# A change to a kernel

A Trainium2 kernel in Tile for eight cores. Each change is traced through the code before it is run; then its result is given, and at the end why.

## The inputs

From the reference program:

~~~python
D_MODEL = 1024
BATCH = 1
SEQ = 2048
DEPTH = 1
SSM_WIDTH = 512
SSM_GROUP = 16
SSM_GROUPS = SSM_WIDTH // SSM_GROUP
SSM_STATE = 64
ATT_HEADS = 8
ATT_HEAD_DIM = 64
ATT_WIDTH = ATT_HEADS * ATT_HEAD_DIM
KV_LATENT = 128
IDX_HEADS = 4
IDX_HEAD_DIM = 64
TOPK_MAX = 256
Q_BLOCK = 128
FFN_HIDDEN = ((-(-8 * D_MODEL // 3) + 255) // 256) * 256
IN_SIZES = (SSM_WIDTH, ATT_WIDTH, KV_LATENT, IDX_HEADS * IDX_HEAD_DIM, IDX_HEAD_DIM, IDX_HEADS, D_MODEL, D_MODEL)
D_IN = sum(IN_SIZES)
EPS = 1e-6
kernel_name = "hybrid_s5_dsa_swiglu_adaln"
~~~

The reference program's inputs, by name, type and shape, before any split over the cores:

~~~text
x: bfloat16 [1, 2048, 1024]
c: bfloat16 [1, 1024]
w_mod: bfloat16 [1, 1024, 6144]
b_mod: bfloat16 [1, 6144]
norm1_g: bfloat16 [1, 1024]
w_in: bfloat16 [1, 1024, 3524]
ssm_a_re: bfloat16 [1, 32, 64]
ssm_a_im: bfloat16 [1, 32, 64]
ssm_log_dt: bfloat16 [1, 32]
ssm_b_re: bfloat16 [1, 32, 64, 16]
ssm_b_im: bfloat16 [1, 32, 64, 16]
ssm_c_re: bfloat16 [1, 32, 16, 64]
ssm_c_im: bfloat16 [1, 32, 16, 64]
ssm_d: bfloat16 [1, 512]
w_ssm_glu: bfloat16 [1, 512, 2048]
b_ssm_glu: bfloat16 [1, 2048]
kv_norm_g: bfloat16 [1, 128]
idx_k_norm_g: bfloat16 [1, 64]
w_uk: bfloat16 [1, 128, 8, 64]
w_uv: bfloat16 [1, 128, 8, 64]
w_attn_proj: bfloat16 [1, 512, 1024]
w_out: bfloat16 [1, 1024, 1024]
norm2_g: bfloat16 [1, 1024]
w_ffn_gate: bfloat16 [1, 1024, 2816]
w_ffn_up: bfloat16 [1, 1024, 2816]
w_ffn_down: bfloat16 [1, 2816, 1024]
final_g: bfloat16 [1024]
~~~

## The kernel

This version passes the check below. Parts that the changes do not touch are left out, as marked.

~~~python
import math
import numpy as np
import concourse.bass as bass
from concourse import mybir
F32 = mybir.dt.float32
BF16 = mybir.dt.bfloat16
F16 = mybir.dt.float16
ACT = mybir.ActivationFunctionType
OP = mybir.AluOpType
AX = mybir.AxisListType
CORES = ("core_a", "core_b", "hbm")
GROUPS = [list(range(8))]
EPS = 1e-6
NEG = -1.0e30
MAGIC = 12582912.0
TWO_PI = 2.0 * math.pi
D, HID, TOPK = 1024, 2816, 256
C_XS, C_Q, C_IX, C_GA = 0, 512, 1024, 1476
N_IX = 452
SPAN = 2.0 ** 13
DELTA = SPAN * 2.0 ** -31
QS = 256.0
NEG_S = -3.0 * SPAN
NIT = 16
NST = 8
NITA = 15
RING = 6
def input_shard_spec():
    return {
        "w_mod": (None, None, CORES),
        "b_mod": (None, CORES),
    }
def kernel(tc, ins, outs):
    nc = tc.nc
    out = outs[0]
    vec, act, pool, pe, sp = nc.vector, nc.scalar, nc.gpsimd, nc.tensor, nc.sync
    import contextlib
    st = contextlib.ExitStack()
    with st:
# ... lines 40 to 46 left out
        def newpool(name):
            phase.close()
            return phase.enter_context(tc.sbuf_pool(name=name, bufs=1, reuse_waits="tile"))
        er = newpool("er")
        ps = st.enter_context(tc.psum_pool(name="ps", bufs=4))
        pl = st.enter_context(tc.psum_pool(name="pl", bufs=2))
        def T(shape, dt, name, p=cst, **kw):
            return p.tile(list(shape), dt, name=name, **kw)
        def mmps(name="mm"):
            return ps.tile([128, 512], F32, name=name, tag="mm")
        def allgather(dst, src, stream=None):
            with tc.collective(replica_groups=GROUPS, shared_outs=[dst], sems=1, stream=stream) as cc:
                (r,) = cc.sems
                n = len(src.shape) - 1
                f = " ".join("abcd"[:n])
                inc = cc.remote_dma_broadcast_einops(dst, src, remote_sem=r, repeat=f"R p {f} -> S p R {f}")
                cc.wait_inc(r, inc, acquire=[dst])
        def alltoall(dst, src, stream=None):
            with tc.collective(replica_groups=GROUPS, shared_outs=[dst], sems=1, stream=stream) as cc:
                (r,) = cc.sems
                inc = cc.remote_dma_broadcast_einops(
                    dst, src, remote_sem=r, rearrange="R (S c) f -> S (R c) f", sizes={"S": 8, "R": 8})
                cc.wait_inc(r, inc, acquire=[dst])
        ET = mybir.EngineType
# ... lines 71 to 85 left out
        def wview(name, c0=None, c1=None):
            v = ins[name][0]
            if c0 is not None:
                v = v[:, c0:c1]
            return v.rearrange("(k p) n -> p k n", p=128)
# ... lines 91 to 94 left out
        pool.affine_select(out=idf[:], in_=idf[:], compare_op=OP.not_equal, fill=1.0, base=0,
                           pattern=[[-1, 128]], channel_multiplier=1)
        mhalf = T([128, 8], F32, "mhalf")
        pool.memset(mhalf[:], -0.5)
        ddB = T([128, 8, 256], F32, "ddB", er)
        pool.iota(ddB[:], pattern=[[1, 8], [8, 256]], base=-1024, channel_multiplier=-8,
# ... lines 101 to 107 left out
        def bcast(ap_1d, n, name):
            t = T([128, n], BF16, name)
            pool.dma_start(t[:], ap_1d.unsqueeze(0).broadcast_to([128, n]))
            return t
# ... lines 112 to 116 left out
        vec.memset(ones_f[:], 1.0)
        idh = T([128, 128], F16, "idh")
        vec.tensor_copy(idh[:], idf[:])
        ones_h = T([128, 128], F16, "ones_h")
        vec.memset(ones_h[:], 1.0)
        def rsqrt_pool(dst, src, w):
            pool.tensor_tensor(out=dst, in0=src, in1=mhalf[:, 0:w], op=OP.pow)
        tp = ps.tile([128, 512], BF16, name="tp", tag="mm")
        pe.transpose(tp[:, 0:8], crw[:, :], idb[0:8, 0:8])
# ... lines 126 to 129 left out
        vec.tensor_tensor(out=cond2[:, :, 1], in0=condf[:], in1=cond2[:, :, 0], op=OP.subtract)
# ... lines 131 to 152 left out
        for kh in range(2):
            pm = pl.tile([128, 1024], F32, name="pm", tag="pb")
# ... lines 155 to 159 left out
        tp2 = ps.tile([128, 512], BF16, name="tp2", tag="mm")
# ... lines 161 to 167 left out
        vec.tensor_tensor(out=m6[:, 1], in0=m6[:, 0], in1=pms[1], op=OP.add)
        vec.tensor_tensor(out=mod6[:], in0=m6[:, 1, :, 0], in1=pvec[:, 24:30], op=OP.add)
        vec.tensor_tensor(out=mod6[:], in0=mod6[:], in1=m6[:, 1, :, 1], op=OP.add)
# ... lines 171 to 173 left out
        sq = [T([128, D], BF16, f"sq{t}", er) for t in range(2)]
        act.activation(sq[0][:], x_sb[:, 0, :], ACT.Square, accum_out=ssv[:, 0:1])
        act.activation(sq[1][:], x_sb[:, 1, :], ACT.Square, accum_out=ssv[:, 1:2])
        vec.tensor_scalar(ssv[:], ssv[:], 1.0 / D, EPS, op0=OP.mult, op1=OP.add)
        rs1 = T([128, 2], F32, "rs1")
# ... lines 179 to 182 left out
        def wtile(name, shape, view, after=None):
            t = T(shape, BF16, name, ring, tag="w", bufs=RING)
            if after is not None:
                vec.tensor_copy(t[:, 0, 0:1], after)
            sp.dma_start(t[:], view)
            return t
        pidg = pool.partition_id()
        def mine(name, pat):
            v = ins[name][0].rearrange("(g s) " + pat + " -> s g " + pat, s=8)
            return v[bass.ds(pidg, 1)].rearrange("o g " + pat + " -> (o g) " + pat)
# ... lines 193 to 215 left out
        vec.scalar_tensor_tensor(out=a1[:], in0=scale1, scalar=1.0, in1=pvec[:, 8:16], op0=OP.add, op1=OP.mult)
        gkm = T([128, 1], F32, "gkm")
        vec.tensor_reduce(out=gkm[:], in_=gk[:], axis=AX.X, op=OP.max, apply_absolute_value=True)
        uh = T([128, 8, 256], BF16, "uh", big)
        ul = T([128, 8, 256], BF16, "ul", er)
        pts_ = [pl.tile([128, 1024], F32, name="pix", tag="pb") for _ in range(2)]
        trs = {}
        def xtrans(k):
            tx = mmps("tx")
            for k2 in range(2):
                for t in range(2):
                    pe.transpose(tx[:, 256 * k2 + 128 * t:256 * k2 + 128 * t + 128], xn[:, t, 128 * (k + k2):128 * (k + k2) + 128], idf[:])
                trs[k + k2] = tx[:, 256 * k2:256 * k2 + 256]
        def proj(k):
            for t in range(2):
                for i, u in enumerate((uh, ul)):
                    pe.matmul(pts_[t][:, 0:N_IX], lhsT=u[:, k, 128 * t:128 * t + 128], rhs=wix[:, k, :],
                              start=(k == 0 and i == 0), stop=(k == 7 and i == 1))
        for k in range(0, 8, 2):
            xtrans(k)
        for k in range(8):
            ut = T([128, 256], F32, "ut", wk, tag="ut", bufs=3)
            act.activation(ut[:], trs[k], ACT.Identity, scale=a1[:, k:k + 1], bias=shift1[:, k:k + 1])
            vec.tensor_copy(uh[:, k, :], ut[:])
            vec.tensor_tensor(out=ul[:, k, :], in0=ut[:], in1=uh[:, k, :], op=OP.subtract)
# ... lines 241 to 250 left out
        svt = ps.tile([128, 512], BF16, name="svt", tag="mm")
        pe.transpose(svt[:, 0:12], rws[:, :], idb[0:12, 0:12])
        act.copy(svec[:], svt[:, 0:12])
        act.activation(dtv[:], ldt[:], ACT.Exp)
        kts = T([128, 256], F16, "kts", er)
        kvs = T([128, 512], F16, "kvs", er)
        st2 = T([128, 2, 2], F32, "st2")
        jq = T([128, 192], BF16, "jq")
        for t in range(2):
            act.activation(jq[:, 0:128], pts_[t][:, 0:128], ACT.Square, scale=128.0 ** -0.5, accum_out=st2[:, t, 0:1])
            act.activation(jq[:, 128:192], pts_[t][:, 384:448], ACT.Square, scale=0.125, accum_out=st2[:, t, 1:2])
        vec.tensor_scalar(st2[:], st2[:], EPS, None, op0=OP.add)
        r2_ = T([128, 2, 2], F32, "r2_")
        rsqrt_pool(r2_[:].rearrange("p a b -> p (a b)"), st2[:].rearrange("p a b -> p (a b)"), 4)
        s8 = T([128, 2, 4], F32, "s8")
        for t in range(2):
            for h in range(4):
                act.activation(jq[:, 0:64], pts_[t][:, 128 + 64 * h:192 + 64 * h], ACT.Square, accum_out=s8[:, t, h:h + 1])
        vec.tensor_scalar(s8[:], s8[:], 1e-30, None, op0=OP.add)
        r8 = T([128, 2, 4], F32, "r8")
        rsqrt_pool(r8[:].rearrange("p a b -> p (a b)"), s8[:].rearrange("p a b -> p (a b)"), 8)
        kth = ps.tile([128, 1024], F16, name="kth", tag="mm")
        for t in range(2):
# ... lines 274 to 277 left out
            vec.tensor_tensor(out=kc[:, 64:128], in0=kn[:], in1=kc[:, 0:64], op=OP.subtract)
            pe.transpose(kth[:, 128 * t:128 * t + 128], kc[:], idh[:])
        act.copy(kts[:], kth[:, 0:256])
        KT = T([128, 8, 256], F16, "KT", big, tag="KT")
# ... lines 282 to 284 left out
        cth = ps.tile([128, 1024], F16, name="cth", tag="mm")
        for t in range(2):
            pe.transpose(cth[:, 128 * t:128 * t + 128], kvs[:, 256 + 128 * t:384 + 128 * t], idh[:])
        act.copy(kvs[:, 0:256], cth[:, 0:256])
        kv = T([128, 8, 512], F16, "kv", big)
# ... lines 290 to 293 left out
        def xs_gen():
            for gp in range(2):
                px = mmps("px")
                for g2 in range(2):
                    g = 2 * gp + g2
                    for k in range(8):
                        pe.matmul(px[:, 256 * g2:256 * g2 + 256], lhsT=wxs[:, k, 128 * g:128 * g + 128], rhs=uh[:, k, :], start=(k == 0), stop=(k == 7))
                        if k % 2:
                            yield
                act.copy(xst[:, 2 * gp:2 * gp + 2, :].rearrange("p a b -> p (a b)"), px[:])
# ... lines 304 to 307 left out
        def q_ops(t):
# ... lines 309 to 313 left out
            def f3():
                vec.tensor_tensor(out=qlo[:], in0=qnb, in1=qh[:], op=OP.subtract)
                th = ps.tile([128, 1024], F16, name="thq", tag="mm")
                for h in range(4):
                    pe.transpose(th[:, 128 * h:128 * h + 128], qh[:, h].rearrange("p a b -> p (a b)"), idh[:])
                act.copy(qhT[:, :, 128 * t:128 * t + 128], th[:, 0:512].rearrange("p (h q) -> p h q", h=4))
                for h in range(4):
                    pe.transpose(th[:, 512 + 128 * h:640 + 128 * h], qlo[:, h].rearrange("p a b -> p (a b)"), idh[:])
                act.copy(qlT[:, :, 128 * t:128 * t + 128], th[:, 512:1024].rearrange("p (h q) -> p h q", h=4))
            return [lambda: vec.scalar_tensor_tensor(out=qn[:], in0=pts_[t][:, 128:384].rearrange("p (h d) -> p h d", d=64), scalar=QS,
# ... lines 324 to 333 left out
        vec.tensor_tensor(out=wa[:], in0=s8[:], in1=r8[:], op=OP.mult)
# ... lines 335 to 338 left out
        vec.tensor_reduce(out=wsum[:], in_=wa[:], axis=AX.X, op=OP.add, apply_absolute_value=True)
# ... lines 340 to 350 left out
        vec.scalar_tensor_tensor(out=a2[:], in0=scale2, scalar=1.0, in1=pvec[:, 16:24], op0=OP.add, op1=OP.mult)
# ... lines 352 to 361 left out
        def low_edge():
            vec.tensor_scalar(wn[:], wrow[:], 0.0, None, op0=OP.min)
            vec.tensor_reduce(out=lo[:], in_=wn[:], axis=AX.X, op=OP.add)
            vec.tensor_scalar(lo[:], lo[:], gkm[:, 0:1], 8.02 * QS, op0=OP.mult, op1=OP.mult)
            vec.tensor_scalar(L0[:], lo[:], -(2.0 ** -10) * SPAN, None, op0=OP.add)
        md = newpool("md")
        def pt_(name, shape=(128, 4)):
            return T(list(shape), F32, name, md)
        def ptt(o, a, b, op):
            pool.tensor_tensor(out=o, in0=a, in1=b, op=op)
        def pts(o, a, s1, s2, o1, o2=None):
            if o2 is None:
                pool.tensor_scalar(o, a, s1, None, op0=o1)
            else:
                pool.tensor_scalar(o, a, s1, s2, op0=o1, op1=o2)
# ... lines 377 to 397 left out
        NP = 9
# ... lines 399 to 403 left out
        def outer(o, v, w):
            ptt(o, v.unsqueeze(1).broadcast_to([128, 4, NP]), w.unsqueeze(2).broadcast_to([128, 4, NP]), OP.mult)
# ... lines 406 to 445 left out
        def tables():
            act.activation(mg[:], mg[:], ACT.Exp)
            act.activation(trg[:].rearrange("p a g n -> p (a g n)"), angf, ACT.Sin, scale=TWO_PI)
            act.activation(lb[:], lba[:], ACT.Sin, scale=TWO_PI)
# ... lines 450 to 452 left out
        def ctab(i):
            tcp = ps.tile([128, 512], BF16, name="tcp", tag="mm")
            pe.transpose(tcp[:, 0:64], crow[:, i].rearrange("p a b -> p (a b)"), idb[0:64, 0:64])
            act.copy(crt[:, i].rearrange("p g c -> p (g c)"), tcp[:, 0:64])
            act.mul(crn[:, i].rearrange("p g c -> p (g c)"), tcp[:, 0:64], -1.0)
# ... lines 458 to 467 left out
        score(1, 12, 16)
        accs = [a[:].rearrange("p r j -> p (r j)") for a in (accA, accB)]
        cst_t = lng
        jkA = T([128, 1024], BF16, "jkA", md, tag="rl", bufs=3)
        def tiny(name, w=1):
            return T([128, w], F32, name, sml, tag=name, bufs=2)
        def countA(neg_thr, name):
            c = tiny(name)
            act.activation(jkA[:], accs[0], ACT.Sign, bias=neg_thr, accum_out=c[:])
            return c
        csA = [countA(nedge[:, e:e + 1], f"pc{e}") for e in range(2)]
        act.activation(lng[:, 0], lng[:, 1], ACT.Identity, bias=actc[:, 0:1])
        lnrs = {}
        for hf in (0, 1):
            lnrs[hf] = T([128, 4, 256], F32, f"lnr{hf}", md, tag=("lnr", "Ep")[hf])
            act.activation(lnrs[hf][:], lng[:, hf], ACT.Identity, bias=actc[:, 1:2])
            act.activation(lnrs[hf][:], lnrs[hf][:], ACT.Identity, bias=actc[:, 2:3])
        for hf in range(2):
            ptt(trg[:, 2 * hf:2 * hf + 2], trg[:, 2 * hf:2 * hf + 2], mg[:, hf].unsqueeze(1).broadcast_to([128, 2, 4, NP]), OP.mult)
# ... lines 487 to 507 left out
        def bc16(a):
            return a.unsqueeze(2).broadcast_to([128, 4, 16])
# ... lines 510 to 518 left out
        WET = T([128, 4, 8, 16], BF16, "WET", md)
        WSWT = T([128, 4, 8, 16], BF16, "WSWT", md)
        WY = T([128, 4, 9, 16], BF16, "WY", md)
        WY2 = T([128, 4, 9, 16], BF16, "WY2", md)
        def pair(dst, n, terms, op):
            os_ = []
            for q, (kd, coef) in enumerate(terms):
                o = T([128, 4, 9, 16], F32, f"pr{q}", md, tag=f"pr{q}")
                ptt(o[:, :, 0:n, :], coef.unsqueeze(2).broadcast_to([128, 4, n, 16]),
                    trg[:, kd, :, 0:n].unsqueeze(3).broadcast_to([128, 4, n, 16]), OP.mult)
                os_.append(o[:, :, 0:n, :])
            ptt(dst[:], os_[0], os_[1], op)
        pair(WET, 8, ((0, bbr[:]), (1, bbi[:])), OP.subtract)
        X = T([128, 4, 256], BF16, "X", big, tag="X")
# ... lines 533 to 537 left out
        def f_cst():
            act.activation(cst_t[:], lng[:], ACT.Sin, scale=TWO_PI)
# ... lines 540 to 543 left out
        def countB(thr, name):
            c = tiny(name)
            vec.tensor_scalar(j16, y16, thr, None, op0=OP.is_ge, op1=OP.add, accum_out=c[:])
            return c
        wukT = T([128, 4, 128], BF16, "wukT", md, tag="dgd")
# ... lines 549 to 551 left out
        def f_wuk():
            tw = ps.tile([128, 512], BF16, name="tw", tag="mm")
            for hp in range(4):
                pe.transpose(tw[:, 128 * hp:128 * hp + 128], wuk[:, 128 * hp:128 * hp + 128], idb[:])
            act.copy(wukT[:].rearrange("p a b -> p (a b)"), tw[:])
        def f_q(gp):
            pq = mmps("pq")
            for g2 in range(2):
                hp = 2 * gp + g2
                for k in range(8):
                    pe.matmul(pq[:, 256 * g2:256 * g2 + 256], lhsT=wq[:, k, 128 * hp:128 * hp + 128], rhs=uh[:, k, :],
                              start=(k == 0), stop=(k == 7))
            act.copy(qT[:, 2 * gp:2 * gp + 2, :].rearrange("p a b -> p (a b)"), pq[:])
        def f_ql(h2, hh):
            pa = mmps("pqa")
            for i in range(2):
                hp = 2 * hh + i
                pe.matmul(pa[:, 256 * i:256 * i + 256], lhsT=wukT[64 * h2:64 * h2 + 64, hp, :],
                          rhs=qT[64 * h2:64 * h2 + 64, hp, :], start=True, stop=True)
            act.mul(qlv[:, 2 * hh:2 * hh + 2, h2, :], pa[:].rearrange("p (a j) -> p a j", a=2), 0.125)
        sga = T([128, 8, 256], BF16, "sga", big, tag="qhl")
        sgb = T([128, 8, 256], BF16, "sgb", big)
        def f_gate(i, fp):
            dst = (sga, sgb)[i // 2]
            pg = mmps("pg")
            for f2 in range(2):
                for k in range(8):
                    c0 = 128 * (2 * fp + f2)
                    pe.matmul(pg[:, 256 * f2:256 * f2 + 256], lhsT=wg[i][:, k, c0:c0 + 128], rhs=uh[:, k, :],
                              start=(k == 0), stop=(k == 7))
            f0 = 4 * (i % 2) + 2 * fp
            act.activation(dst[:, f0:f0 + 2, :].rearrange("p a b -> p (a b)"), pg[:], ACT.Sigmoid)
        gbc = T([128, 3, D], BF16, "gbc", big)
        mrow = T([24, 128], BF16, "mrow")
        def f_row():
            tpm = ps.tile([128, 512], BF16, name="tpm", tag="mm")
            pe.transpose(tpm[0:24, 0:128], m24[:], idb[:])
            act.copy(mrow[:], tpm[0:24, 0:128])
        def f_gbc(i, q):
            pb_ = mmps("pbc")
            for k in range(4):
                pe.matmul(pb_[:, 128 * k:128 * k + 128],
                          lhsT=idb[0:24, 8 * i + 4 * q + k:8 * i + 4 * q + k + 1].broadcast_to([24, 128]),
                          rhs=mrow[:], start=True, stop=True)
            act.copy(gbc[:, i, 512 * q:512 * q + 512], pb_[:])
        wes = {}
        def f_we(src, nm):
            dst = T([128, 4, 128], BF16, nm, md, tag="wsw" if nm == "WSW" else nm)
            wes[nm] = dst
            tt_ = ps.tile([128, 512], BF16, name="tt_", tag="mm")
            for g in range(4):
                pe.transpose(tt_[:, 128 * g:128 * g + 128], src[:, g].rearrange("p l c -> p (l c)"), idb[:])
            act.copy(dst[:].rearrange("p g m -> p (g m)"), tt_[:])
        ss = {}
        WT = T([128, 4, 128], BF16, "WT", md)
        def f_toep():
            fpad = T([128, 4, 240], BF16, "fpad", md)
            ypad = T([128, 4, 256], BF16, "ypad", md)
            ss["pads"] = (fpad, ypad)
            pair(WY2, 9, ((3, crn[:, 0]), (2, crn[:, 1])), OP.add)
            pool.memset(fpad[:], 0.0)
            pool.memset(ypad[:], 0.0)
            ss["dgd"] = dgd = T([128, 4, 128], BF16, "dgd", md, tag="dgd")
            for g in range(4):
                pts(dgd[:, g, :], idf[:], svec[:, 8 + g:9 + g], None, OP.mult)
            pool.tensor_copy(fpad[:, :, 112:128], WET[:, :, 7, :])
            pool.tensor_copy(ypad[:, :, 128:256], WY[:, :, 0:8, :].rearrange("p g l c -> p g (l c)"))
        def f_ptz():
            (fpad, ypad), dgd = ss["pads"], ss["dgd"]
            ptz = pl.tile([128, 1024], F32, name="ptz", tag="pb")
            for g in range(4):
                for l in range(8):
                    pe.matmul(ptz[:, 128 * g:128 * g + 128], lhsT=fpad[:, g, 112 - 16 * l:240 - 16 * l],
                              rhs=ypad[:, g, 128 - 16 * l:256 - 16 * l], start=(l == 0), stop=False)
                pe.matmul(ptz[:, 128 * g:128 * g + 128], lhsT=idb[:], rhs=dgd[:, g, :], start=False, stop=True)
            act.copy(WT[:].rearrange("p g m -> p (g m)"), ptz[:, 0:512])
        def f_ep(gp):
            if gp == 0:
                ss["Ep"] = T([128, 4, 256], F32, "Ep", md, tag="Ep")
                ss["Zs"] = T([128, 4, 256], F32, "Zs", md, tag="lnr")
                pool.memset(ss["Zs"][:, :, 0:1], 0.0)
            pe1, pe2 = mmps("pe1"), mmps("pe2")
            for g2 in range(2):
                g = 2 * gp + g2
                pe.matmul(pe1[:, 256 * g2:256 * g2 + 256], lhsT=wes["WE"][:, g, :], rhs=X[:, g, :], start=True, stop=True)
                pe.matmul(pe2[:, 256 * g2:256 * g2 + 256], lhsT=wes["WSW"][:, g, :], rhs=X[:, g, :], start=True, stop=True)
            sl = slice(2 * gp, 2 * gp + 2)
            t1 = T([128, 512], F32, "t1", md, tag="rl", bufs=3)
            ev = ss["Ep"][:, sl].rearrange("p a b -> p (a b)")
            vec.tensor_tensor(out=ev, in0=pe1[:], in1=CTt[:, sl].rearrange("p a b -> p (a b)"), op=OP.mult)
            vec.tensor_tensor(out=t1[:], in0=pe2[:], in1=STt[:, sl].rearrange("p a b -> p (a b)"), op=OP.mult)
            ptt(ev, ev, t1[:], OP.add)
        def f_zs(gp):
            Ep, Zs = ss["Ep"], ss["Zs"]
            for g in (2 * gp, 2 * gp + 1):
                vec.tensor_tensor_scan(out=Zs[:, g, 1:256], data0=m8[:, g:g + 1].broadcast_to([128, 255]), data1=Ep[:, g, 0:255],
                                       initial=0.0, op0=OP.mult, op1=OP.add)
            if gp == 0:
                ss["zc"] = T([128, 4, 256], BF16, "zc", md, tag="zc")
                ss["zsn"] = T([128, 4, 256], BF16, "zsn", md, tag="zsn")
                pool.memset(ss["zc"][:, :, 0:1], 0.0)
                pool.memset(ss["zsn"][:, :, 0:1], 0.0)
            sl = slice(2 * gp, 2 * gp + 2)
            ptt(ss["zc"][:, sl, 1:256], Zs[:, sl, 1:256], CTt[:, sl, 0:255], OP.mult)
            ptt(ss["zsn"][:, sl, 1:256], Zs[:, sl, 1:256], STt[:, sl, 0:255], OP.mult)
        gy = T([128, 4, 256], BF16, "gy", big, tag="xst")
        def f_y(gp):
            py = mmps("py")
            for g2 in range(2):
                g = 2 * gp + g2
                o = py[:, 256 * g2:256 * g2 + 256]
                pe.matmul(o, lhsT=WT[:, g, :], rhs=X[:, g, :], start=True, stop=False)
                pe.matmul(o, lhsT=WY[:, g, 1:9, :].rearrange("p l c -> p (l c)"), rhs=ss["zc"][:, g, :], start=False, stop=False)
                pe.matmul(o, lhsT=WY2[:, g, 1:9, :].rearrange("p l c -> p (l c)"), rhs=ss["zsn"][:, g, :], start=False, stop=True)
            act.activation(gy[:, 2 * gp:2 * gp + 2, :].rearrange("p a b -> p (a b)"), py[:], ACT.Gelu_apprx_tanh)
        from functools import partial as P_
        fill = {0: [f_wuk, P_(f_q, 0)], 1: [P_(f_q, 1)], 2: [P_(f_we, WET, "WE"), P_(f_ql, 0, 0)],
                3: [P_(f_we, WSWT, "WSW"), P_(f_ql, 0, 1)], 4: [P_(f_ql, 1, 0), f_cst], 5: [P_(f_ep, 0), P_(f_ql, 1, 1)],
                6: [P_(f_ep, 1), f_toep], 7: [P_(f_gate, 0, 0)], 8: [P_(f_zs, 0), P_(f_gate, 0, 1)], 9: [P_(f_zs, 1), P_(f_gate, 1, 0)],
                10: [P_(f_gate, 1, 1)], 11: [P_(f_gate, 2, 0)], 12: [P_(f_gate, 2, 1), P_(f_gate, 3, 0)],
                13: [f_ptz, P_(f_gate, 3, 1)], 14: [P_(f_y, 0)], 15: [P_(f_y, 1)]}
        tw_ = [dict(lo=L0[:, t:t + 1], cs=[]) for t in range(2)]
        nw = T([128, NIT + 1], F32, "nw", sml, bufs=1)
        ttA = tiny("ttA")
        def begin(t):
            z = tw_[t]
            z["hi"] = tiny(f"hi{t}")
            vec.tensor_scalar(z["hi"][:], z["lo"], SPAN, None, op0=OP.add)
            ms = []
            for e in range(2):
                m, n_ = tiny(f"m{t}{e}"), tiny(f"n{t}{e}")
                vec.tensor_scalar(m[:], z["cs"][e][:], cuts[t], NEG, op0=OP.is_lt, op1=OP.mult)
                vec.tensor_scalar(n_[:], z["cs"][e][:], cuts[t], -NEG, op0=OP.is_ge, op1=OP.mult)
                ms.append((m, n_))
            for e, edge in enumerate(edges):
                l2, h2 = tiny(f"l{t}{e}"), tiny(f"h{t}{e}")
                vec.tensor_scalar(l2[:], ms[e][0][:], edge, z["lo"], op0=OP.add, op1=OP.max)
                vec.tensor_scalar(h2[:], ms[e][1][:], edge, z["hi"][:, 0:1], op0=OP.add, op1=OP.min)
                z["lo"], z["hi"] = l2[:], h2
            z["wd"] = tiny(f"wd{t}")
            vec.tensor_tensor(out=z["wd"][:], in0=z["hi"][:], in1=z["lo"], op=OP.subtract)
            z["wt"] = T([128, NIT + 1], F32, f"wt{t}", sml, bufs=1)
            vec.tensor_scalar(z["wt"][:], pw2[:], z["wd"][:, 0:1], 0.5, op0=OP.mult, op1=OP.mult)
        vec.tensor_copy(y16, accs[1])
        tw_[0]["cs"] = csA
        tw_[1]["cs"] = [countB(edges[e], f"pd{e}") for e in range(2)]
        begin(1)
        wt1 = tw_[1]["wt"]
        tt1 = tiny("ttB")
        vec.tensor_tensor(out=tt1[:], in0=tw_[1]["lo"], in1=wt1[:, 0:1], op=OP.add)
        loB = None
        state = [None, [tt1[:], wt1]]
        itA = [0]
        def stepA():
            i = itA[0]
            itA[0] += 1
            nt = state[0][0]
            c = countA(nt[:, 0:1], "cA")
            sg_ = tiny("sgA")
            act.activation(sg_[:], c[:], ACT.Sign, bias=ncut[:, 0:1])
            state[0][2] = sg_
            if i + 1 < NITA:
                n2 = tiny("ntA")
                act.activation(n2[:], sg_[:], ACT.Identity, scale=nw[:, i + 1:i + 2], bias=nt[:, 0:1])
                state[0][0] = n2
        for i in range(NIT):
            tt, wt = state[1]
            ib = i % NST
            ix = ib if ib == NST - 1 else ib + 1
            c = countB(tt, "cB")
            dl = tiny("dlB")
            vec.tensor_scalar(dl[:], c[:], cuts[1], wt[:, ib:ib + 1], op0=OP.is_ge, op1=OP.mult)
            tn = tiny("ttB")
            vec.scalar_tensor_tensor(out=tn[:], in0=dl[:], scalar=wt[:, ix:ix + 1], in1=tt, op0=OP.subtract, op1=OP.add)
            state[1][0] = tn[:]
            if ib == NST - 1:
                th_ = tiny("thB")
                vec.tensor_scalar(th_[:], tn[:], wt[:, ib:ib + 1], None, op0=OP.add)
                if loB is None:
                    ta = tiny("taB")
                    vec.scalar_tensor_tensor(out=ta[:], in0=tn[:], scalar=-1.0, in1=th_[:], op0=OP.mult, op1=OP.max)
                    th_ = ta
                fz = tiny("fzB")
                vec.tensor_scalar(fz[:], th_[:], 2.0 ** -10, 2.0 ** -23, op0=OP.mult, op1=OP.add)
                l2 = tiny("l2B")
                if loB is None:
                    vec.tensor_tensor(out=l2[:], in0=tn[:], in1=fz[:], op=OP.subtract)
                else:
                    vec.scalar_tensor_tensor(out=l2[:], in0=tn[:], scalar=fz[:, 0:1], in1=loB, op0=OP.subtract, op1=OP.add)
                w2 = tiny("w2B")
                vec.scalar_tensor_tensor(out=w2[:], in0=fz[:], scalar=2.0, in1=wt[:, ib:ib + 1], op0=OP.mult, op1=OP.add)
                if i + 1 < NIT:
                    wt = T([128, NIT + 1], F32, "wtB", sml, bufs=1)
                    vec.tensor_scalar(wt[:], pw2[:], w2[:, 0:1], 0.5, op0=OP.mult, op1=OP.mult)
                    loB = l2[:]
                    vec.tensor_scalar(y16, accs[1], loB, None, op0=OP.subtract)
                    state[1] = [wt[:, 0:1], wt]
                else:
                    state[1] = [l2, w2]
            if i == 0:
                begin(0)
                vec.tensor_scalar(nw[:], tw_[0]["wt"][:], -1.0, None, op0=OP.mult)
                vec.tensor_scalar(ttA[:], tw_[0]["lo"], -1.0, nw[:, 0:1], op0=OP.mult, op1=OP.add)
                state[0] = [ttA, tw_[0]["wt"], None]
            elif i <= NITA - 3:
                stepA()
            for fn in fill.get(i, ()):
                fn()
        mbA = T([128, 1024], BF16, "mbA", big)
        mbB = T([128, 2048], BF16, "mbB", big)
        mbs = (mbA, mbB)
        def finish(t):
            tot = 1024 * (t + 1)
            if t == 0:
                sgh = tiny("sgh")
                vec.tensor_scalar(sgh[:], state[0][2][:], -1.0, 0.5, op0=OP.add, op1=OP.mult)
                loA = tiny("loA")
                vec.scalar_tensor_tensor(out=loA[:], in0=sgh[:], scalar=state[0][1][:, NITA - 1:NITA], in1=state[0][0][:],
                                         op0=OP.mult, op1=OP.subtract)
                state[0] = [loA, state[0][1][:, NITA - 1:NITA]]
            lo, wd_ = state[t]
            nhi = tiny(f"nhi{t}")
            vec.tensor_scalar(nhi[:], lo[:], -1.0, wd_[:, 0:1], op0=OP.mult, op1=OP.subtract)
            hi = tiny(f"hi{t}")
            vec.tensor_tensor(out=hi[:], in0=lo[:], in1=wd_[:, 0:1], op=OP.add)
            low = tiny(f"low{t}")
            vec.scalar_tensor_tensor(out=low[:], in0=wd_[:, 0:1], scalar=-0.5, in1=lo[:], op0=OP.mult, op1=OP.add)
            c = tiny(f"ch{t}", t + 1)
            for i in range(t + 1):
                junk = pl.tile([128, 1024], F32, name="junk", tag="pb")
                act.activation(junk[:], accs[t][:, 1024 * i:1024 * i + 1024], ACT.Sign, bias=nhi[:, 0:1], accum_out=c[:, i:i + 1])
            eng = (pool, vec)[t]
            y = wide if t == 1 else T([128, 1024], F32, "yA", big, tag="KT")
            eng.tensor_scalar(y[:], accs[t], hi[:, 0:1], NEG, op0=OP.is_ge, op1=OP.mult)
            eng.tensor_tensor(out=y[:], in0=y[:], in1=accs[t], op=OP.add)
            yield
            v9 = tiny(f"v9{t}", 9)
            vec.memset(v9[:, 8:9], NEG)
            vec.max(out=v9[:, 0:8], in_=y[:])
            yield
            rk = tiny(f"rk{t}")
            vec.tensor_scalar(rk[:], c[:, 0:1], -1.0, 2.0 * TOPK - 2.5 - tot, op0=OP.mult, op1=OP.add)
            if t == 1:
                vec.tensor_tensor(out=rk[:], in0=rk[:], in1=c[:, 1:2], op=OP.subtract)
            vec.tensor_scalar(rk[:], rk[:], 16.0, None, op0=OP.min)
            yield
            oh = tiny(f"oh{t}", 9)
            vec.tensor_scalar(oh[:], idx9[:], rk[:, 0:1], None, op0=OP.subtract)
            yield
            vec.tensor_tensor(out=oh[:], in0=oh[:], in1=oh[:], op=OP.mult)
            yield
            vec.scalar_tensor_tensor(out=oh[:], in0=oh[:], scalar=1.0, in1=v9[:], op0=OP.is_lt, op1=OP.mult)
            yield
            thr = tiny(f"thr{t}")
            vec.tensor_reduce(out=thr[:], in_=oh[:], axis=AX.X, op=OP.add)
            yield
            vec.tensor_tensor(out=thr[:], in0=thr[:], in1=low[:], op=OP.max)
            eng.tensor_scalar(mbs[t][:], accs[t], thr[:, 0:1], NEG, op0=OP.is_lt, op1=OP.mult)
        for _ in finish(1):
            while itA[0] < NITA:
                stepA()
        finA = finish(0)
        next(finA)
        wglu = [wtile(f"wglu{i}", [128, 2, 2048], wview("w_ssm_glu")[:, 2 * i:2 * i + 2, :]) for i in range(2)]
        wap = wtile("wap", [128, 4, 1024], wview("w_attn_proj"))
        wo = [wtile(f"wo{i}", [128, 4, 1024], wview("w_out")[:, 4 * i:4 * i + 4, :]) for i in range(2)]
        GY = T([128, 4, 256], BF16, "GY", big, tag="X")
        alltoall(GY[:].rearrange("p g j -> p (g j)"), gy[:].rearrange("p g j -> p (g j)"))
        yss = T([128, 8, 256], BF16, "yss", big)
        hb = T([128, 8], F32, "hb")
        vec.tensor_scalar(hb[:], pvec[:, 38:46], 0.5, None, op0=OP.mult)
        pvs = {}
        def glu_a(f):
            pv = mmps("pv")
            for half in range(2):
                for g in range(4):
                    c0 = 1024 * half + 128 * f
                    pe.matmul(pv[:, 256 * half:256 * half + 256], lhsT=wglu[g // 2][:, g % 2, c0:c0 + 128], rhs=GY[:, g, :],
                              start=(g == 0), stop=(g == 3))
            sg = T([128, 256], F32, "sg", wk)
            act.activation(sg[:], pv[:, 256:512], ACT.Tanh, scale=0.5, bias=hb[:, f:f + 1])
            pool.tensor_scalar(sg[:], sg[:], 0.5, 0.5, op0=OP.mult, op1=OP.add)
            pool.tensor_tensor(out=sg[:], in0=sg[:], in1=sga[:, f, :], op=OP.mult)
            pvs[f] = (pv, sg)
        def glu_b(f):
            pv, sg = pvs.pop(f)
            vec.scalar_tensor_tensor(out=yss[:, f, :], in0=pv[:, 0:256], scalar=pvec[:, 30 + f:31 + f], in1=sg[:], op0=OP.add, op1=OP.mult)
        at = newpool("at")
        attT = T([128, 4, 256], BF16, "attT", big)
        heads = [(t, h) for t in (1, 0) for h in range(8)]
        hs = [{} for _ in heads]
        pairs, oTs = {}, {}
        def a_logits(n):
            t, h = heads[n]
            w = (128, 256)[t]
            rsl = 512 // w
            hs[n]["pb"] = []
            for hf in range(t + 1):
                pb = pl.tile([128, 1024], F32, name="pb", tag="pb")
                for q2 in range(2):
                    r0 = (hf * 2 + q2) * rsl
                    pe.matmul(pb[:, 512 * q2:512 * q2 + 512], lhsT=qlat[:, h, 128 * t:128 * t + 128],
                              rhs=cT[:, r0:r0 + rsl, 0:w], start=True, stop=True)
                hs[n]["pb"].append(pb)
        def a_mask(n):
            t, h = heads[n]
            ng = T([128, 2048], F32, "ng", at, tag="ng", bufs=2)
            m0 = -NEG
            for hf, pb in enumerate(hs[n]["pb"]):
                m1 = T([128, 1], F32, "m1", sml, tag="m1", bufs=6)
                vec.tensor_tensor_reduce(out=ng[:, 1024 * hf:1024 * hf + 1024], in0=pb[:], in1=mbs[t][:, 1024 * hf:1024 * hf + 1024],
                                         scale=-1.0, scalar=m0, op0=OP.add, op1=OP.min, accum_out=m1[:])
                m0 = m1[:, 0:1]
            hs[n].update(ng=ng, m=m0)
        def a_exp(n):
            t, h = heads[n]
            tot = 1024 * (t + 1)
            if n % 2 == 0:
                pairs[n // 2] = dict(Z=T([128, 2], F32, "Z", sml, tag="Z", bufs=3), PT=T([128, 16, 2, 128], F16, "PT", at, tag="PT", bufs=2))
            P = T([128, 2048], F16, "P", at, tag="P", bufs=2)
            act.activation(P[:, 0:tot], hs[n]["ng"][:, 0:tot], ACT.Exp, scale=-1.0, bias=hs[n]["m"],
                           accum_out=pairs[n // 2]["Z"][:, n % 2:n % 2 + 1])
            hs[n]["P"] = P
        def a_trans(n):
            t, h = heads[n]
            hs[n]["tr"] = []
            for k8 in range(t + 1):
                tr = ps.tile([128, 8, 128], F16, name="tr", tag="mm")
                for j in range(8):
                    pe.transpose(tr[:, j, :], hs[n]["P"][:, 1024 * k8 + 128 * j:1024 * k8 + 128 * j + 128], idh[:])
                hs[n]["tr"].append(tr)
        def a_evict(n):
            t, h = heads[n]
            for k8, tr in enumerate(hs[n]["tr"]):
                o = pairs[n // 2]["PT"][:, 8 * k8:8 * k8 + 8, n % 2, :]
                if (k8 if t == 1 else n % 2) == 0:
                    vec.tensor_copy(o, tr[:])
                else:
                    act.copy(o, tr[:])
        def a_sums(p):
            z = pairs[p]
            vec.reciprocal(z["Z"][:], z["Z"][:])
            dgz = T([128, 2, 128], F16, "dgz", sml)
            for i in range(2):
                vec.tensor_scalar(dgz[:, i, :], idh[:], z["Z"][:, i:i + 1], None, op0=OP.mult)
            pz = mmps("pz")
            pe.matmul(pz[:, 0:256], lhsT=ones_h[:], rhs=dgz[:].rearrange("p h q -> p (h q)"), start=True, stop=True)
            z["zb"] = T([128, 256], F32, "zb", at, tag="zb", bufs=2)
            z["pz"] = pz
        def a_values(p):
            t = heads[2 * p][0]
            z = pairs[p]
            nkt = 8 * (t + 1)
            z["po"] = po = mmps("po")
            for kt in range(nkt):
                cw = cN[:, kt, 0, :] if t == 0 else cN[:, kt // 2, kt % 2, :]
                pe.matmul(po[:, 0:256], lhsT=cw, rhs=z["PT"][:, kt].rearrange("p h q -> p (h q)"), start=(kt == 0), stop=(kt == nkt - 1))
        def a_scale(p):
            t = heads[2 * p][0]
            z = pairs[p]
            if t not in oTs:
                oTs[t] = T([128, 8, 128], F16, "oT", at, tag="oT", bufs=2)
            zb = z["zb"]
            h0 = heads[2 * p][1]
            vec.tensor_tensor(out=oTs[t][:, h0:h0 + 2, :].rearrange("p h q -> p (h q)"), in0=z["po"][:, 0:256], in1=zb[:], op=OP.mult)
        def a_out(t):
            pu = mmps("pu")
            for h in range(8):
                pe.matmul(pu[64 * (h % 2):64 * (h % 2) + 64, 128 * (h // 2):128 * (h // 2) + 128],
                          lhsT=wuv[:, 64 * h:64 * h + 64], rhs=oTs[t][:, h, :], start=True, stop=True)
            act.copy(attT[:, :, 128 * t:128 * t + 128], pu[:].rearrange("p (a q) -> p a q", a=4))
        a_logits(0)
        a_mask(0)
        a_logits(1)
        for n in range(18):
            if n < 16:
                a_exp(n)
            if n >= 4 and n % 2 == 0:
                a_scale(n // 2 - 2)
            if 0 < n < 17:
                a_evict(n - 1)
            if n >= 2 and n % 2 == 0 and n < 17:
                a_sums(n // 2 - 1)
                act.copy(pairs[n // 2 - 1]["zb"][:], pairs[n // 2 - 1]["pz"][:, 0:256])
            if n == 10:
                a_out(1)
            if 8 < n < 17:
                glu_b(n - 9)
            if n + 1 < 16:
                a_mask(n + 1)
            if 1 <= n <= 5:
                next(finA, None)
                next(finA, None)
            if n < 16:
                a_trans(n)
            if n + 2 < 16:
                a_logits(n + 2)
            if 8 <= n < 16:
                glu_a(n - 8)
            if n >= 2 and n % 2 == 0 and n < 17:
                a_values(n // 2 - 1)
        a_scale(7)
        a_out(0)
        start.close()
        tc.no_sync_barrier()
        f_row()
        for i in range(3):
            for q in range(2):
                f_gbc(i, q)
        lt = newpool("lt")
        mg_ = T([128, 8, 256], BF16, "mrg", lt)
        for f in range(8):
            pp = mmps("pp")
            for k in range(4):
                pe.matmul(pp[:, 0:256], lhsT=wap[:, k, 128 * f:128 * f + 128], rhs=attT[:, k, :], start=(k == 0), stop=(k == 3))
            tmp = T([128, 256], F32, "mt", wk)
            vec.tensor_tensor(out=tmp[:], in0=pp[:, 0:256], in1=sgb[:, f, :], op=OP.mult)
            vec.tensor_tensor(out=mg_[:, f, :], in0=tmp[:], in1=yss[:, f, :], op=OP.add)
        h = T([128, 2, D], F32, "h", big, tag="accB")
        u2 = T([128, 8, 256], BF16, "u2", lt)
        def row_rstd(t, name):
            sqh = T([128, D], BF16, "sqh", lt, tag="sqh")
            v = T([128, 1], F32, name + "v", sml, tag=f"{name}v{t}")
            act.activation(sqh[:], h[:, t, :], ACT.Square, scale=D ** -0.5, accum_out=v[:])
            vec.tensor_scalar(v[:], v[:], EPS, None, op0=OP.add)
            r = T([128, 1], F32, name, sml, tag=f"{name}r{t}")
            rsqrt_pool(r[:], v[:], 1)
            return r
        for t in range(2):
            for q in range(2):
                pw = mmps("pw")
                cs = slice(512 * q, 512 * q + 512)
                for k in range(8):
                    pe.matmul(pw[:], lhsT=mg_[:, k, 128 * t:128 * t + 128], rhs=wo[k // 4][:, k % 4, cs], start=(k == 0), stop=(k == 7))
                tmp = T([128, 512], F32, "tg", lt, tag="tg", bufs=2)
                vec.tensor_tensor(out=tmp[:], in0=pw[:], in1=gbc[:, 0, cs], op=OP.mult)
                vec.tensor_tensor(out=h[:, t, cs], in0=tmp[:], in1=x_sb[:, t, cs], op=OP.add)
            r2 = row_rstd(t, "r2")
            hn = T([128, D], BF16, "hn", lt, tag="ob", bufs=2)
            vec.tensor_scalar(hn[:], h[:, t, :], r2[:, 0:1], None, op0=OP.mult)
            tu = ps.tile([128, 1024], BF16, name="tu", tag="mm")
            for k in range(8):
                pe.transpose(tu[:, 128 * k:128 * k + 128], hn[:, 128 * k:128 * k + 128], idb[:])
            for k in range(8):
                act.activation(u2[:, k, 128 * t:128 * t + 128], tu[:, 128 * k:128 * k + 128], ACT.Identity,
                               scale=a2[:, k:k + 1], bias=shift2[:, k:k + 1])
        hid = T([128, 22, 256], BF16, "hid", lt)
        for ch in range(11):
            wgu = T([128, 2, 8, 256], BF16, "wgu", ring, tag="w", bufs=RING)
            sp.dma_start(wgu[:, 0], wgv[:, :, 256 * ch:256 * ch + 256])
            sp.dma_start(wgu[:, 1], wuv_[:, :, 256 * ch:256 * ch + 256])
            for i2 in range(2):
                pf = mmps("pf")
                for q in range(2):
                    for k in range(8):
                        pe.matmul(pf[:, 256 * q:256 * q + 256], lhsT=wgu[:, q, k, 128 * i2:128 * i2 + 128], rhs=u2[:, k, :],
                                  start=(k == 0), stop=(k == 7))
                sl_ = T([128, 256], F32, "sl_", wk)
                act.activation(sl_[:], pf[:, 0:256], ACT.Silu)
                vec.tensor_tensor(out=hid[:, 2 * ch + i2, :], in0=sl_[:], in1=pf[:, 256:512], op=OP.mult)
        wd = []
        for i in range(6):
            kn_ = 4 if i < 5 else 2
            w = T([128, 4, D], BF16, "wd", ring, tag="w", bufs=RING)
            sp.dma_start(w[:, 0:kn_], wdv[:, 4 * i:4 * i + kn_, :])
            wd.append(w)
        ov = out[0].rearrange("(t j l) d -> j t l d", l=8, j=128)
        for t in range(2):
            pd = pl.tile([128, 1024], F32, name="pd", tag="pb")
            for k in range(22):
                for q in range(2):
                    pe.matmul(pd[:, 512 * q:512 * q + 512], lhsT=hid[:, k, 128 * t:128 * t + 128],
                              rhs=wd[k // 4][:, k % 4, 512 * q:512 * q + 512], start=(k == 0), stop=(k == 21))
            for q in range(2):
                cs = slice(512 * q, 512 * q + 512)
                tmp = T([128, 512], F32, "tg", lt, tag="tg", bufs=2)
                vec.tensor_tensor(out=tmp[:], in0=pd[:, cs], in1=gbc[:, 1, cs], op=OP.mult)
                vec.tensor_tensor(out=h[:, t, cs], in0=tmp[:], in1=h[:, t, cs], op=OP.add)
            r3 = row_rstd(t, "r3")
            ob = T([128, D], BF16, "ob", lt, tag="ob", bufs=2)
            vec.scalar_tensor_tensor(out=ob[:], in0=h[:, t, :], scalar=r3[:, 0:1], in1=gbc[:, 2, :], op0=OP.mult, op1=OP.mult)
            rec = T([128, 8, D], BF16, "rec", lt, tag="rec", bufs=2)
            allgather(rec[:], ob[:])
            sp.dma_start(ov[:, t], rec[:])
~~~

## The check

Each version is built for the chip and then run in the instruction-level simulator with its race detector on. The run must end, and the outputs must be finite and agree with the reference within bounds. A version can fail by a data race, a semaphore race, a deadlock, NaN or inf, wrong values, a read of memory that it has not written, or a refusal by the build. The simulator fills memory that was never written with NaN and refuses most reads of bytes that still belong to an earlier tile. Tile gives a tile its slot at its first write; tiles of one tag take their slots in the order in which the code first writes them, while other ready work may be reordered; a deadlock over slots is found when the kernel is built.

## Change 1, to the kernel above

~~~diff
--- before.py
+++ after.py
@@ -778,8 +778,7 @@
             vec.scalar_tensor_tensor(out=low[:], in0=wd_[:, 0:1], scalar=-0.5, in1=lo[:], op0=OP.mult, op1=OP.add)
             c = tiny(f"ch{t}", t + 1)
             for i in range(t + 1):
-                junk = pl.tile([128, 1024], F32, name="junk", tag="pb")
-                act.activation(junk[:], accs[t][:, 1024 * i:1024 * i + 1024], ACT.Sign, bias=nhi[:, 0:1], accum_out=c[:, i:i + 1])
+                act.activation(jkA[:], accs[t][:, 1024 * i:1024 * i + 1024], ACT.Sign, bias=nhi[:, 0:1], accum_out=c[:, i:i + 1])
             eng = (pool, vec)[t]
             y = wide if t == 1 else T([128, 1024], F32, "yA", big, tag="KT")
             eng.tensor_scalar(y[:], accs[t], hi[:, 0:1], NEG, op0=OP.is_ge, op1=OP.mult)
@@ -807,6 +806,8 @@
             yield
             vec.tensor_tensor(out=thr[:], in0=thr[:], in1=low[:], op=OP.max)
             eng.tensor_scalar(mbs[t][:], accs[t], thr[:, 0:1], NEG, op0=OP.is_lt, op1=OP.mult)
+        warm = tiny("warm")
+        act.activation(warm[:], mhalf[:, 0:1], ACT.Exp)
         for _ in finish(1):
             while itA[0] < NITA:
                 stepA()
@@ -893,7 +894,7 @@
             vec.reciprocal(z["Z"][:], z["Z"][:])
             dgz = T([128, 2, 128], F16, "dgz", sml)
             for i in range(2):
-                vec.tensor_scalar(dgz[:, i, :], idh[:], z["Z"][:, i:i + 1], None, op0=OP.mult)
+                pool.tensor_scalar(dgz[:, i, :], idh[:], z["Z"][:, i:i + 1], None, op0=OP.mult)
             pz = mmps("pz")
             pe.matmul(pz[:, 0:256], lhsT=ones_h[:], rhs=dgz[:].rearrange("p h q -> p (h q)"), start=True, stop=True)
             z["zb"] = T([128, 256], F32, "zb", at, tag="zb", bufs=2)
@@ -913,7 +914,7 @@
                 oTs[t] = T([128, 8, 128], F16, "oT", at, tag="oT", bufs=2)
             zb = z["zb"]
             h0 = heads[2 * p][1]
-            vec.tensor_tensor(out=oTs[t][:, h0:h0 + 2, :].rearrange("p h q -> p (h q)"), in0=z["po"][:, 0:256], in1=zb[:], op=OP.mult)
+            pool.tensor_tensor(out=oTs[t][:, h0:h0 + 2, :].rearrange("p h q -> p (h q)"), in0=z["po"][:, 0:256], in1=zb[:], op=OP.mult)
         def a_out(t):
             pu = mmps("pu")
             for h in range(8):
@@ -935,10 +936,12 @@
                 act.copy(pairs[n // 2 - 1]["zb"][:], pairs[n // 2 - 1]["pz"][:, 0:256])
             if n == 10:
                 a_out(1)
+            if 8 <= n < 16:
+                glu_a(n - 8)
+            if n + 1 < 16:
+                a_mask(n + 1)
             if 8 < n < 17:
                 glu_b(n - 9)
-            if n + 1 < 16:
-                a_mask(n + 1)
             if 1 <= n <= 5:
                 next(finA, None)
                 next(finA, None)
@@ -946,8 +949,6 @@
                 a_trans(n)
             if n + 2 < 16:
                 a_logits(n + 2)
-            if 8 <= n < 16:
-                glu_a(n - 8)
             if n >= 2 and n % 2 == 0 and n < 17:
                 a_values(n // 2 - 1)
         a_scale(7)
~~~

### Trace

1. Hunks in order.
   - `finish`: the `junk` tiles (PSUM pool `pl`, tag "pb") go; ScalarE writes `jkA` (SBUF, BF16, tag "rl", bufs=3) instead.
   - Before `finish(1)`: new tile `warm` [128,1] F32 in `sml`, written by an Exp over `mhalf[:, 0:1]`.
   - `a_sums`: the two `dgz` multiplies move from VectorE to GpSimd.
   - `a_scale`: the multiply of `z["po"]` by `zb` into `oT` moves from VectorE to GpSimd.
   - Loop over n: `glu_a(n - 8)` moves up, ahead of `a_mask(n + 1)`; `glu_b(n - 9)` moves behind `a_mask`. PSUM tag "mm" (4 slots) and the `sg` tile in `wk` are touched.

2. `jkA`: is the shape right, and is the tile alive? `accs[t][:, 1024 * i:1024 * i + 1024]` is 1024 wide, as `jkA` is. For t=1 both i=0 and i=1 write it, and for t=0 i=0 does. All are ScalarE writes into a tile which nothing reads; the used result is `accum_out=c[:, i:i + 1]`, in separate columns. In tag "rl", the printed later tiles are the `t1` of `f_ep(0)` and of `f_ep(1)`; with `jkA` they fill three slots, so neither printed tile needs its slot. `jkA` is in `md`, which `newpool("at")` closes. The counts in `finish(0)` run in `next(finA)`, before the first yield and before `newpool("at")`, so no write to `jkA` is traced after the close. The remaining `stepA` calls inside the `finish(1)` loop also come before it.

3. "pb" loses three tiles. Does a wait go missing? The `junk` tiles held nothing that was read. The next "pb" tiles are `ptz`'s successors in `a_logits`, and the one that takes `ptz`'s slot still waits for `ptz`'s copy by the slot release. Sign is legal with an SBUF output. This hunk closes.

4. `warm`: `pool.memset(mhalf[:], -0.5)` writes its input early, and `mhalf` comes from the default pool `cst`. Exp(-0.5) is finite and `warm` is never read. No other tile has that tag.

5. `dgz` on GpSimd: operands are `idh` (SBUF F16), `z["Z"][:, i:i + 1]` (SBUF F32) and `dgz` (SBUF). `vec.reciprocal` writes Z on another engine; Tile adds that dependency, and `pz`'s matmul waits on the new writer in the same way. No PSUM operand here; legal.

6. `a_scale` on GpSimd: where does each operand live? `zb` is `T([128, 256], F32, "zb", at, ...)`, SBUF. `oTs[t]` is from `at`, SBUF. `in0=z["po"][:, 0:256]` comes from `z["po"] = po = mmps("po")`, and `mmps` returns `ps.tile([128, 512], F32, name=name, tag="mm")`, with `ps = st.enter_context(tc.psum_pool(name="ps", bufs=4))`. So `in0` is PSUM. The Trainium skill (PSUM — Partial Sum Buffer) states that GpSimd has no PSUM read or write port and that any GpSimd op with a PSUM operand fails the back end's verifier.

7. Is there a way around it on the path? The call is explicit `pool.tensor_tensor` with `pool` bound to `nc.gpsimd`, not `nc.any`, so no engine choice can move it. First trip: n=4 gives `a_scale(0)`, reading `po` of pair 0. Middle trip: n=10 gives `a_scale(3)`. Last trips: n=16 gives `a_scale(6)`, then `a_scale(7)` after the loop. All eight instructions carry the PSUM operand, and no condition skips them. The copy `act.copy(pairs[n // 2 - 1]["zb"][:], ...)` moves only `pz` to SBUF, never `po`.

8. The moved `glu_a`: do "mm" slots suffice? At n=8: `pz` of pair 3, `pv` 0, `tr` 8, `po` 3. At n=9: `tr` 8 is evicted first, then `pv` 1 is made, then `glu_b(0)` frees `pv` 0, then `tr` 9. At n=10: `a_scale(3)` frees `po` 3, `tr` 9 is evicted, then `pz` 4, `pu`, `pv` 2 while `pv` 1 waits for `glu_b(1)`. Held at once are `pv` 1, `pv` 2, `pu` and `pz`, at most four. At n=15: `pv` 7 is made beside `pv` 6; n=16 runs `glu_b(7)`. No shortage of PSUM appears.

9. `sg` has the same overlap: the ScalarE write of `sg` 1 now precedes `glu_b(0)` in the code, so two are live. The depth of `wk` is in lines left out, so whether a second slot exists is not settled here. If it were one, a slot wait could arise; that stays only possible.

10. Weighing: the PSUM operand on GpSimd is certain on every schedule and is a static operand rule, met when the instruction is built or verified, before any simulation. The `sg` depth is unknown and ranks below it. The forecast is a refusal by the build at `a_scale`.

Verdict before the run: the build refuses it (chance of passing: 2 in 100).

### Result

The version was refused by the build.

~~~text
ValueError: I-1699 (InstTensorTensor): ins[0], tensor 'po_1641', is in PSUM, which the Pool engine (nc.gpsimd) cannot read or write, and the compiler refuses it. Issue this instruction on nc.vector or nc.scalar, or give it a tensor in SBUF
~~~

## Why change 1 failed

Another version passed the same check. Against the failing version:

~~~diff
--- before.py
+++ after.py
@@ -914,7 +914,7 @@
                 oTs[t] = T([128, 8, 128], F16, "oT", at, tag="oT", bufs=2)
             zb = z["zb"]
             h0 = heads[2 * p][1]
-            pool.tensor_tensor(out=oTs[t][:, h0:h0 + 2, :].rearrange("p h q -> p (h q)"), in0=z["po"][:, 0:256], in1=zb[:], op=OP.mult)
+            vec.tensor_tensor(out=oTs[t][:, h0:h0 + 2, :].rearrange("p h q -> p (h q)"), in0=z["po"][:, 0:256], in1=zb[:], op=OP.mult)
         def a_out(t):
             pu = mmps("pu")
             for h in range(8):
~~~

The message names an `InstTensorTensor` whose `ins[0]`, tensor `po_1641`, lies in PSUM while the instruction is issued on Pool. That fits `a_scale`: `pool.tensor_tensor(... in0=z["po"][:, 0:256], in1=zb[:], op=OP.mult)`.

`z["po"]` is set in `a_values` by `z["po"] = po = mmps("po")`. `mmps` returns a tile of `ps`, which is made by `tc.psum_pool(name="ps", bufs=4)`. The other operands are in SBUF: `zb` and `oT` both come from `at`. Before the change this multiply stood on `vec`, which can read PSUM.

The deciding rule is stated by the message and, in agreement, by the Trainium skill's PSUM page: GpSimd has no PSUM port, and the back end's verifier rejects a GpSimd op with a PSUM operand. `pool` is bound to `nc.gpsimd`, so no engine choice can move the instruction. The loop issues the call for pairs 0 to 6 (n = 4, 6, ... 16) and `a_scale(7)` follows it: eight instructions, each with its own pair's `po`, a PSUM tile, as `in0`. The build stops at one of them.

The repair puts `vec.tensor_tensor` back with the same operands. That cures the fault, because the read now comes from an engine that has a PSUM port.

On a chip. The build refuses this version, so no program exists and nothing reaches a chip.

The trace in hindsight. The forecast was right. Step 6 decided it by following `z["po"]` through `mmps` to `psum_pool`; step 7 closed the escape routes, and its trips recount correctly: pair 0 at n=4, pair 3 at n=10, pair 6 at n=16, then pair 7.

Step 8's four "mm" tiles at n=10 (`pz`, `pu`, two `pv`) hold as an upper bound: in the order of the code the copies of `pz` and `pu` come before `pv` 2 is written.

Step 9 left the depth of `wk` open because its lines are left out. The other version differs only in the engine of `a_scale` and keeps the moved `glu_a` and `glu_b`; it passed the check, so the doubt about `sg` did not become a failure there. The same pass covers the `jkA`, `warm` and `dgz` edits.

To carry over. When an elementwise instruction is moved from VectorE to GpSimd, trace every operand, inputs included, back to the pool that made its tile: one PSUM operand makes the build refuse it, although a neighbouring move with only SBUF operands, such as `dgz`, is accepted.
